# A change to a kernel

A Trainium2 kernel in raw Bass. Each change is traced through the code before it is run; then its result is given, and at the end why.

## The inputs

From the reference program:

~~~python
D_MODEL = 1024
BATCH = 1
SEQ = 512
DEPTH = 1
CTX_LEN = 256
GRID_W = 64
CHUNK = 64
N_DIR = 2
GLA_HEADS = 4
GLA_DK = 64
GLA_DV = 128
GLA_RANK = 16
GLA_TAU = 16.0
GLA_QK = GLA_HEADS * GLA_DK
GLA_V = GLA_HEADS * GLA_DV
GDN_HEADS = 4
GDN_DK = 128
GDN_DV = 128
GDN_QK = GDN_HEADS * GDN_DK
GDN_V = GDN_HEADS * GDN_DV
CONV_K = 3
CONV_CH = 2 * GDN_QK + GDN_V
EPS = 1e-6
SPLIT_SIZES = (GLA_QK, GLA_QK, GLA_V, GLA_V, N_DIR * GLA_RANK,
               GDN_QK, GDN_QK, GDN_V, GDN_V, N_DIR * GDN_HEADS, N_DIR * GDN_HEADS,
               2 * D_MODEL)
D_IN = sum(SPLIT_SIZES)
DEPTH_2 = 2
HEAD_DIM = 64
NSA_HEADS = 4
NSA_KV_HEADS = 1
CMP_LEN = 32
CMP_STRIDE = 16
CMP_HIDDEN = 128
SEL_BLOCK = 64
SEL_TOP = 16
NSA_WINDOW = 512
MLA_HEADS = 4
MLA_Q_RANK = 256
MLA_KV_RANK = 128
MLA_NOPE = 64
MLA_ROPE = 32
MLA_V = 64
ROPE_THETA = 10000.0
SWA_HEADS = 8
SWA_KV_HEADS = 1
SWA_WINDOW = 128
REL_BUCKETS = 32
REL_MAX_DIST = 512
N_BIAS_HEADS = NSA_HEADS + SWA_HEADS
NEG = -1e30
def setup_inputs(seed=0):
    out = dict(first_inputs(seed))
    for name, value in second_inputs(seed + 1).items():
        if name != "x":
            out[name + "_2"] = value
    return out
def setup_inputs(seed=0):
    import zlib
    import numpy as np
    out = dict(_drawn_inputs(seed))
    spreads = {}
    factors = {'c_ctx': 2.693,
     'gla_ub': 5.999,
     'gla_onorm': 4.464,
     'gdn_onorm': 4.427,
     'b_gate': 4.251,
     'mla_q_norm_2': 3.016,
     'swa_sinks_2': 6.147}
    for name, (base, spread) in spreads.items():
        noise = np.random.default_rng([zlib.crc32(name.encode()), seed]).standard_normal(out[name].shape)
        drawn = base * np.exp(spread * noise) if base else spread * noise
        out[name] = __import__('jax').numpy.asarray(drawn.astype(out[name].dtype))
    for name, factor in factors.items():
        out[name] = (out[name] * factor).astype(out[name].dtype)
    return out
~~~

## The kernel

This version passes the check below. Parts that the changes do not touch are left out, as marked.

~~~python
import itertools
import numpy as np
import concourse.bass as bass
from concourse import mybir
F32 = mybir.dt.float32
ACT = mybir.ActivationFunctionType
ALU = mybir.AluOpType
AX = mybir.AxisListType
EPS = 1e-6
NEG = -1e30
AQ, AK, AV, AG, ALR, BQ, BK, BV, BG, BB, MG = 0, 256, 512, 1024, 1536, 1568, 2080, 2592, 3104, 3616, 3632
N_Q, N_KV, N_G, M_CQ, M_CKV, M_KR, S_Q, S_KV, ZC = 0, 256, 640, 652, 908, 1036, 1068, 1580, 1708
C_ID, C_TRI, C_ONES, C_BLK, C_LVL, C_NST, C_INC, C_EYE, C_ROPE, C_OK, C_REV = 0, 128, 384, 512, 640, 1408, 1536, 1664, 1728, 1856, 1857
# ... lines 14 to 25 left out
    def mark(self, *name):
        self.at[name] = self.n
# ... lines 28 to 32 left out
        self.go, self.sem, self.count, self.seen = eng, sem, count, {}
    def wait_ge(self, sem, value):
        if value > self.seen.get(sem, 0):
            self.seen[sem] = value
            self.go.wait_ge(sem, value)
# ... lines 38 to 44 left out
        self.banks, self.k, self.ring, self.of, self.before, self.emptied = banks, 0, list(range(8)), {}, {}, {}
    def begin(self):
        self.k, self.ring, self.now = 0, list(range(8)), {}
    def take(self, t, *name, bank=None):
        b = bank
        if b is None:
            b = self.ring[self.k % len(self.ring)]
            self.k += 1
        if b in self.now:
            for sem, value in self.emptied.get(self.now[b], ()):
                t.wait_ge(sem, value)
        self.now[b] = name
        self.of[name] = b
        return self.banks[b]
    def __getitem__(self, name):
        return self.banks[self.of.get(name, 0)]
    def empty(self, sem, count, *name):
        self.emptied[name] = self.emptied.get(name, ()) + ((sem, count.n),)
def program(nc, I, out):
    nc_allow = nc.allow_non_contiguous_dma(reason="small strided loads")
    nc_allow.__enter__()
    sv, sa, sg, st = (nc.alloc_semaphore(f"{e}_finished") for e in ("vector", "scalar", "gpsimd", "tensor"))
    nv, na, ng, nt = Count(), Count(), Count(), Count()
    counts = {"v": (sv, nv), "a": (sa, na), "g": (sg, ng), "t": (st, nt)}
    def landing(name):
        return nc.alloc_semaphore(f"{name}_landed")
    def meet(e, where):
        e.wait_ge(sv, nv["at", where])
        e.wait_ge(sa, na["at", where])
        e.wait_ge(sg, ng["at", where])
# ... lines 75 to 77 left out
    TOT = 53184
    AR = nc.alloc_sbuf_tensor("AR", [128, TOT], F32)
# ... lines 80 to 85 left out
    ps = Banks([nc.alloc_psum_tensor(f"P{i}", [128, 512], F32) for i in range(8)])
    def mm(t, o, l, r, s, p):
        return t.matmul(o, l, r, start=s, stop=p, skip_group_check=True)
# ... lines 89 to 91 left out
    wl = []
# ... lines 93 to 100 left out
    def weights(t, k):
        t.wait_ge(s_ring[k % RS], 16 * sum(wparts(i) for i in range(k % RS, k + 1, RS)))
        return wviews(k)
    def load(s, k):
        if k >= RS:
            s.wait_ge(st, nt["weights", k - RS])
        for d, (src, t, n) in zip(wviews(k), wl[k]):
            c = 0
            for part in (src if isinstance(src, list) else [src]):
                w = part.shape[2]
                s.go.dma_start(d[:, :, c:c + w], part).then_inc(s_ring[k % RS], 16)
                c += w
    wmod_v = I["w_mod"][0].rearrange("(p t) n -> p t n", t=8)
    win_v = I["w_in"][0].rearrange("(t p) n -> p t n", p=128)
    def wm(c, n=512):
        return (wmod_v[:, :, c:c + n], 8, n)
    def wi(c, n=512):
        return (win_v[:, :, c:c + n], 8, n)
    wl += [[wi(AQ)], [wi(ALR, 32), wi(BB, 16)], [wi(AV)], [wi(AG)], [wi(BQ)], [wi(BK)], [wi(BV)], [wi(BG)]]
    wla_v = I["w_gla_out"][0].rearrange("(t p) n -> p t n", p=128)
# ... lines 121 to 129 stand in the diff
        w2 = I["w_in_2"][l].rearrange("(t p) n -> p t n", p=128)
        wo2 = I["w_out_2"][l].rearrange("(t p) n -> p t n", p=128)
        def cols(*parts):
            return ([w2[:, :, c:c + n] for c, n in parts], 8, sum(n for _, n in parts))
        wl.append([cols((N_Q, 256), (384, 64), (512, 64), (256, 128))])
        wl.append([cols((448, 64), (576, 64), (N_G, 12), (S_KV + 64, 64)), cols((S_KV, 64))])
        wl.append([cols((M_CQ, 416))])
        wl.append([cols((S_Q, 512))])
        for kv in range(2):
# ... lines 139 to 145 left out
    csv = cs.rearrange("p (t j) -> p t j", j=2)
# ... lines 147 to 152 left out
    nstrict, incl = ([cst[:, c + 64 * n:c + 64 * n + 64] for n in range(2)] for c in (C_NST, C_INC))
# ... lines 154 to 161 left out
    gt_bc = sb(1024)
    keep0 = top[0]
# ... lines 164 to 174 left out
    for name, _, k in ROWS:
        R[name] = nrows
        nrows += k
    def vc(name, k=0, w=1):
        return vec[:, R[name] + k:R[name] + k + w]
# ... lines 180 to 192 left out
    hT = sb(8 * 512).rearrange("p (t n) -> p t n", t=8)
# ... lines 194 to 198 left out
    def setup_s(s):
        s.go.dma_start(csv[:, :, 0], I["c"][0].rearrange("(p t) -> p t", t=8)).then_inc(s_c, 16)
        s.go.dma_start(csv[:, :, 1], I["c_ctx"].rearrange("(p t) -> p t", t=8)).then_inc(s_c, 16)
        s.go.dma_start(cst, I["consts"]).then_inc(s_cst, 16)
        for name, ap, k in ROWS:
            s.go.dma_start(stage[R[name]:R[name] + k, 0:128], ap).then_inc(s_rows, 16)
        s.go.dma_start(stage2[0:108, 0:128], I["gdn_conv"][0].rearrange("a b (m p) -> (a b m) p", p=128)).then_inc(s_rows, 16)
        s.go.dma_start(oh[0:33, 0:640], I["onehot"][:, 0:640]).then_inc(s_oh, 16)
        s.go.dma_start(oh[0:33, 640:1280], I["onehot"][:, 1024:1664]).then_inc(s_oh, 16)
        s.go.dma_start(rl[0:12, :], I["rel_bias_2"]).then_inc(s_rl, 16)
# ... lines 209 to 291 left out
            v.do.tensor_scalar(hT[:, m, :], ps["hT", m][:, :], modA[:, m:m + 1], modB[:, m:m + 1], ALU.mult, ALU.add).then_inc(sv, nv())
# ... lines 293 to 295 left out
        a.do.activation(o, x, ACT.Ln, bias=eps_c[0:x.shape[0], :], scale=scale).then_inc(sa, na())
        a.do.activation(o, o, ACT.Exp, bias=0.0, scale=-0.5).then_inc(sa, na())
    def setup_a(a):
        a.wait_ge(s_c, 32)
        a.do.activation(cs, cs, ACT.Silu, bias=0.0, scale=1.0).then_inc(sa, na("silu_c"))
# ... lines 301 to 316 left out
    gap_lo, gap_hi = keep0, keep0 + 6 * 1024 + 4096
    class Space:
        def __init__(self, a, b, hi):
            self.a, self.b, self.hi = a, b, hi
        def __call__(self, n):
            if self.a + n <= self.hi:
                self.a += n
                return AR[:, self.a - n:self.a]
            self.b += n
            assert self.b <= TOT, self.b
            return AR[:, self.b - n:self.b]
    def projT(t, p, w, c, m, lo, hi, name):
        hx = hT if lo else hC
        for t8 in range(8):
            x = mm(t.go, p[0:m, 0:hi - lo], w[:, t8, c:c + m], hx[:, t8, :], t8 == 0, t8 == 7)
        x.then_inc(st, nt(*name))
    def projN(t, p, w, c, n, a, name):
        hx, b = (hC, a) if a < 2 else (hT, a - 2)
        for t8 in range(8):
            x = mm(t.go, p[:, 0:n], hx[:, t8, 128 * b:128 * b + 128], w[:, t8, c:c + n], t8 == 0, t8 == 7)
        x.then_inc(st, nt(*name))
    M = Space(gap_lo, hT_end, gap_hi)
    yaT = M(2048).rearrange("p (h n) -> p h n", h=4)
# ... lines 340 to 362 left out
    SH = M(2048).rearrange("p (a c n) -> p a c n", a=2, c=8)
    rmf = rm.rearrange("p a n -> p (a n)")
    SP_ = rmf[:, 0:512].rearrange("p (a k n) -> p a k n", a=2, k=2)
# ... lines 366 to 412 left out
        ps.ring = [0, 1, 2, 3]
# ... lines 414 to 427 left out
        ps.ring = list(range(8))
# ... lines 429 to 438 left out
        for step in range(12):
# ... lines 440 to 502 left out
        v.do.scalar_tensor_tensor(out=u, in0=u, scalar=0.0, in1=u2, op0=ALU.max, op1=ALU.add).then_inc(sv, nv())
        v.do.scalar_tensor_tensor(out=glog, in0=u, scalar=-1.0, in1=tabs[:, 0:8].unsqueeze(1).to_broadcast([128, 6, 8]),
                                  op0=ALU.mult, op1=ALU.mult).then_inc(sv, nv())
# ... lines 506 to 532 left out
    def gla_sums_v(v, hp):
        qs = slice(2 * hp, 2 * hp + 2)
        v.wait_ge(sa, na["softplus"])
        v.do.scalar_tensor_tensor(out=U[:, qs, :], in0=U[:, qs, :], scalar=0.0, in1=E[:, qs, :], op0=ALU.min, op1=ALU.subtract).then_inc(sv, nv())
# ... lines 537 to 592 left out
    def gla_chain_v(v, hp):
# ... lines 594 to 597 left out
        for step in range(11):
            for n in range(2):
                c = step_of(n, step)
                nx = step_of(n, step + 1)
                dst = SH[:, n, nx - 4, :] if step >= 3 else SP_[:, n, step % 2, :]
# ... lines 603 to 631 left out
        a_.do.activation(u2, u, ACT.Abs, bias=0.0, scale=1.0).then_inc(sa, na())
        a_.do.activation(u2, u2, ACT.Exp, bias=0.0, scale=-1.0).then_inc(sa, na())
        a_.do.activation(u2, u2, ACT.Ln, bias=one_c, scale=1.0).then_inc(sa, na())
# ... lines 635 to 637 left out
        a_.do.activation(E, U, ACT.Abs, bias=0.0, scale=1.0).then_inc(sa, na())
        a_.do.activation(E, E, ACT.Exp, bias=0.0, scale=-1.0).then_inc(sa, na())
        a_.do.activation(E, E, ACT.Ln, bias=one_c, scale=1.0).then_inc(sa, na("softplus"))
# ... lines 641 to 677 left out
    def gla_ends_a(a_, hp):
        for n in range(2):
            a_.wait_ge(sv, nv["kx", hp, n])
            a_.do.activation(E[:, n, :], E[:, n, :], ACT.Exp, bias=0.0, scale=1.0 / 16).then_inc(sa, na("kd", hp, n))
            for a0, a1 in ((0, 4), (4, 6)):
# ... lines 683 to 685 left out
                a_.do.activation(KN[:, n, a0:a1, :], ps["kn", hp, n, a0][:, 0:128 * (a1 - a0)].rearrange("p (a n) -> p a n", n=128),
                                 ACT.Copy, bias=0.0, scale=1.0).then_inc(sa, na("kn", hp, n, a0))
                ps.empty(sa, na, "kn", hp, n, a0)
    def gla_out_a(a_, hp):
        for a in range(4):
            a_.wait_ge(st, nt["oa", hp, a])
            a_.do.activation(oA[:, a, 256 * hp:256 * hp + 256], ps["oa", hp, a][:, 0:256], ACT.Copy, bias=0.0, scale=1.0).then_inc(sa, na())
            ps.empty(sa, na, "oa", hp, a)
    def gla_g(g):
        meet(g, "setup")
        g.do.memset(up[0:32, :], 0.0).then_inc(sg, ng("up0"))
        g.do.memset(rm, 1.0).then_inc(sg, ng())
        g.do.memset(rm[:, 0, 0:768:64], 0.0).then_inc(sg, ng())
        g.do.memset(rm[:, 1, 63:768:64], 0.0).then_inc(sg, ng("rm"))
        g.do.memset(QP, 0.0).then_inc(sg, ng())
        g.do.memset(QE, 0.0).then_inc(sg, ng())
        g.do.memset(KI, 0.0).then_inc(sg, ng("zero"))
# ... lines 703 to 705 left out
    VT_ = Space(*mark2, gap_hi)
    KQ = VT_(5120).rearrange("p (h n) -> p h n", h=4)
    KT, QT = KQ[:, :, 0:768], KQ[:, :, 768:1280]
    oB = VT_(2048).rearrange("p (a n) -> p a n", a=4)
    VT_at = VT_.b
    VT = VT_(3072).rearrange("p (h n) -> p h n", h=4)
    assert VT_.b == VT_at + 3072
    gdm = (VT_.a, VT_.b)
    def head_norm_v(v, o, sq, s4, name):
# ... lines 715 to 717 left out
        v.do.tensor_reduce(s4, sv4, AX.X, ALU.add).then_inc(sv, nv("heads", name))
        v.wait_ge(sa, na["heads", name])
        v.do.tensor_tensor(sv4, ov.rearrange("p (k d) -> p k d", d=128), s4.unsqueeze(2).to_broadcast([128, 16, 128]), ALU.mult).then_inc(sv, nv())
# ... lines 721 to 736 left out
    def gated_a(a, yT, onorm, name):
        for h in range(4):
            a.wait_ge(st, nt["yT", name, h])
            a.do.activation(yT[:, h, :], ps["yT", name, h][:, :], ACT.Copy, bias=0.0, scale=onorm).then_inc(sa, na("y", name))
# ... lines 741 to 762 left out
    Cv = Space(*gdm, gap_hi)
    CI = Cv(1536).rearrange("p (b n) -> p b n", b=2)
    CO = Cv(1536).rearrange("p (b n) -> p b n", b=2)
# ... lines 766 to 775 stand in the diff
        w, = wviews(4)
        for m in range(12):
            if m % 4 == 0 and m:
                w, = weights(t, 4 + m // 4)
            if m >= 2:
                p = ps.take(t, "conv", m, 256)
                projT(t, p, w, 128 * (m % 4), 128, 256, 768, ("conv", m, 256))
# ... lines 783 to 787 left out
            if m == 9:
                for k in range(len(segs)):
                    t.wait_ge(sg, ng["square", k])
# ... lines 791 to 799 left out
    def conv_a(a):
        meet(a, "ya")
        def from_psum(m):
            b = m % 2
            mid = cvec[:, 48 + m:49 + m]
            for lo, hi in ((256, 768), (0, 256)) if m >= 4 else ((256, 768),):
                p = ps["conv", m, lo]
                a.wait_ge(st, nt["conv", m, lo])
                a.do.activation(CI[:, b, lo:hi], p[:, 0:hi - lo], ACT.Copy, bias=0.0, scale=1.0).then_inc(sa, na())
                a.do.activation(CO[:, b, lo:hi], p[:, 0:hi - lo], ACT.Copy, bias=0.0, scale=mid).then_inc(sa, na("taps", m))
                ps.empty(sa, na, "conv", m, lo)
        from_psum(0)
        for m in range(12):
# ... lines 813 to 816 left out
            a.do.activation((QT, KT, VT)[m // 4][:, m % 4, :], CO[:, m % 2, lo:768], ACT.Silu, bias=0.0, scale=1.0).then_inc(sa, na("silu", m))
# ... lines 818 to 830 left out
    def conv_v(v):
        meet(v, "ya")
        for m in range(12):
# ... lines 834 to 840 left out
            for i in range(3):
                for c in range(3):
# ... lines 843 to 847 left out
                    v.do.scalar_tensor_tensor(out=o_, in0=xi[:, r0 + i - 1:r1 + i - 1, c0 + c - 1:c1 + c - 1], scalar=tap(i, c), in1=o_,
                                              op0=ALU.mult, op1=ALU.add).then_inc(sv, nv("conv", m))
            if m >= 4:
                for c in (0, 2):
                    c0, c1 = max(0, 1 - c), min(256, 257 - c)
                    o_ = CO[:, b, c0:c1]
                    v.do.scalar_tensor_tensor(out=o_, in0=CI[:, b, c0 + c - 1:c1 + c - 1], scalar=tap(1, c), in1=o_,
                                              op0=ALU.mult, op1=ALU.add).then_inc(sv, nv("conv", m))
# ... lines 856 to 861 left out
    def conv_g(g):
        meet(g, "ya")
        for m in range(8):
            g.wait_ge(sa, na["silu", m])
            for k in squares_of(m):
                g.do.tensor_tensor(sqs[k], segs[k][0], segs[k][0], ALU.mult).then_inc(sg, ng("square", k))
        for k, (xv, sc) in enumerate(segs):
            if sc == 1.0:
                g.wait_ge(sa, na["l2", k])
                g.do.tensor_tensor(xv, xv, sqs[k], ALU.mult).then_inc(sg, ng())
        ng.mark("at", "conv")
    class Free:
        def __init__(self, *parts):
            self.parts = [list(x) for x in parts]
        def __call__(self, n):
            for x in self.parts:
                if x[1] - x[0] >= n:
                    x[0] += n
                    return AR[:, x[0] - n:x[0]]
            raise AssertionError(n)
# ... lines 882 to 906 stand in the diff
        return x.rearrange("p (b j) -> p b j", b=4)
    def blocks(x):
        return x.rearrange("p (h c j) -> p h c j", h=2, c=2)
    def over64(x):
        return x.unsqueeze(2).to_broadcast([128, 4, 64])
    def mask4(x):
        return x.unsqueeze(1).to_broadcast([128, 4, 64])
    def rows(h):
        return slice(64 * (h % 2), 64 * (h % 2) + 64)
    def blk_of(h, c, w=64):
# ... lines 917 to 929 stand in the diff
    def delta_t(t):
        meet(t, "conv")
        p = ps.take(t, "gam")
        pv = p[:, 0:144].rearrange("p (q n a h c) -> p q n a h c", q=3, n=2, a=6, h=2)
        for c in range(2):
            for n in range(2):
                for h2 in range(2):
# ... lines 937 to 941 left out
        for a in TILES:
# ... lines 943 to 951 left out
            x.then_inc(st, nt("kk", a))
# ... lines 953 to 958 left out
        banks = [itertools.cycle((2 * n, 2 * n + 1)) for n in range(2)]
# ... lines 960 to 966 left out
        def turn(n, k_):
            t.wait_ge(sg, ng["a", n, k_])
# ... lines 969 to 976 left out
        def main(n, k_, a):
            for k in range(1, 6):
                t.wait_ge(sv, nv["xt1", n, k_])
                t.wait_ge(sg, ng["x1", n, k_])
# ... lines 981 to 1003 left out
            t.wait_ge(sa, na["vN", a])
# ... lines 1005 to 1009 left out
            for h2 in range(2):
                if h2:
                    yield
                    t.wait_ge(st, nt["ww0", n, k_])
                for h, c in BLOCKS:
                    if h % 2 == h2:
                        b = 64 * (2 * h + c)
                        x = mm(t.go, p[:, b:b + 64], KNd[rows(h), a, blk_of(h, c, 128)], XG[n][rows(h), blk_of(h, c)], True, True)
                x.then_inc(st, nt("ww" if h2 else "ww0", n, k_))
# ... lines 1019 to 1051 stand in the diff
                    x.then_inc(st, nt("sn", n, i))
                yield
                yield
# ... lines 1055 to 1067 stand in the diff
        p = ps["gam",]
        pv = p[:, 0:144].rearrange("p (q n a k) -> p q n a k", q=3, n=2, a=6)
        v.wait_ge(st, nt["gam"])
        v.do.tensor_copy(gam, pv[:, 0]).then_inc(sv, nv("gam"))
        v.do.tensor_tensor(ed, pv[:, 1], gam, ALU.subtract).then_inc(sv, nv("ed"))
        v.do.tensor_copy(be, pv[:, 2]).then_inc(sv, nv("be"))
        v.wait_ge(sa, na["eg"])
        v.do.scalar_tensor_tensor(out=nbe, in0=eg, scalar=-1.0, in1=be, op0=ALU.mult, op1=ALU.mult).then_inc(sv, nv())
        ps.empty(sv, nv, "gam")
# ... lines 1077 to 1087 stand in the diff
            v.wait_ge(st, nt["pg", n, k_])
            if k_:
                v.wait_ge(sg, ng["aq", n, k_ - 1])
            v.do.tensor_tensor(b4(Ed[n]), b4(ps["pg", n, k_][:, 0:256]), over64(gam[:, n, ORDER[n][k_], :]), ALU.subtract).then_inc(sv, nv("d", n, k_))
            ps.empty(sv, nv, "pg", n, k_)
        def turn(n, k_):
# ... lines 1094 to 1096 left out
            v.do.tensor_tensor(b4(XX[n][:, 0:256]), b4(ps["aT", n, k_][:, 0:256]), mask4(level[n][0]), ALU.mult).then_inc(sv, nv("xt1", n, k_))
# ... lines 1098 to 1102 left out
        def main(n, k_, a):
            for k in range(1, 6):
                v.wait_ge(st, nt["y", n, k_, k])
                v.do.tensor_tensor(b4(YH[n]), b4(ps["y", n, k_, k][:, 0:256]), mask4(level[n][k]), ALU.mult).then_inc(sv, nv("yh", n, k_, k))
# ... lines 1107 to 1116 left out
            v.do.tensor_tensor(b4(XB[n]), xt, over64(be[:, n, a, :]), ALU.mult).then_inc(sv, nv("xb", n, k_))
            v.do.tensor_tensor(b4(XG[n]), xt, over64(nbe[:, n, a, :]), ALU.mult).then_inc(sv, nv("xg", n, k_))
            ps.empty(sv, nv, "xx", n, k_, 5)
            yield
            if k_ < 5:
                turn(n, k_ + 1)
            yield
            yield
# ... lines 1125 to 1132 stand in the diff
                u_, vn = blocks(Ud[n])[:, :, c, :], blocks(VN[n])[:, :, c, :]
                v.wait_ge(sa, na["uu", n, k_])
                if k_:
                    v.wait_ge(st, nt["chain", n, k_ - 1])
                if i == 0:
                    v.do.tensor_copy(vn, u_).then_inc(sv, nv("vn", n, i))
                else:
                    v.wait_ge(st, nt["ws", n, i])
                    v.do.tensor_tensor(vn, u_, ps["ws", n, i][:, 0:256].rearrange("p (h d) -> p h d", h=2), ALU.add).then_inc(sv, nv("vn", n, i))
# ... lines 1142 to 1148 stand in the diff
                    ps.empty(sv, nv, "qs", n, i)
                    if not first:
                        v.do.tensor_tensor(o, o, t_, ALU.add).then_inc(sv, nv())
# ... lines 1152 to 1158 stand in the diff
                    for h2 in range(2):
                        p = ps["sn", n, i, h2][:, 0:256].rearrange("p (h d) -> p h d", h=2)
# ... lines 1161 to 1167 stand in the diff
            if isx:
                o = blocks(oB[:, a - 2, :])
                v.wait_ge(st, nt["o2_", n, k_])
# ... lines 1171 to 1177 stand in the diff
        a_.wait_ge(sv, nv["gam"])
        a_.do.activation(eg, gam, ACT.Exp, bias=0.0, scale=1.0).then_inc(sa, na("eg"))
        a_.wait_ge(sv, nv["ed"])
        a_.do.activation(ed, ed, ACT.Exp, bias=0.0, scale=1.0).then_inc(sa, na("ed"))
        a_.wait_ge(st, nt["gam"])
        a_.wait_ge(sv, nv["be"])
# ... lines 1184 to 1188 left out
        def decay(n, k_):
            a_.wait_ge(sv, nv["d", n, k_])
            a_.do.activation(Ed[n], Ed[n], ACT.Abs, bias=0.0, scale=1.0).then_inc(sa, na())
            a_.do.activation(Ed[n], Ed[n], ACT.Exp, bias=0.0, scale=-1.0).then_inc(sa, na("e", n, k_))
        for a in TILES:
            for name, dst in (("kN", KNd), ("vN", VK)):
                a_.wait_ge(st, nt[name, a])
                a_.do.activation(dst[:, a, :], ps[name, a][:, :], ACT.Copy, bias=0.0, scale=1.0).then_inc(sa, na(name, a))
# ... lines 1197 to 1199 left out
        def main(n, k_, a):
            for k in range(1, 5):
                yield
                a_.wait_ge(st, nt["xx", n, k_, k])
                a_.do.activation(XX[n], ps["xx", n, k_, k][:, :], ACT.Copy, bias=0.0, scale=1.0).then_inc(sa, na("xx", n, k_, k))
# ... lines 1205 to 1213 left out
            a_.do.activation(Ud[n], ps["uu", n, k_][:, :], ACT.Copy, bias=0.0, scale=1.0).then_inc(sa, na("uu", n, k_))
            ps.empty(sa, na, "uu", n, k_)
            yield
            a_.wait_ge(st, nt["ww", n, k_])
            if k_:
                a_.wait_ge(st, nt["ws", n, 2 * k_ - 1])
# ... lines 1220 to 1226 stand in the diff
        g.wait_ge(sv, nv["be"])
# ... lines 1228 to 1256 stand in the diff
            lower(n, 0)
        for n in range(2):
            first_level(n, 0)
            queries(n, 0)
        def main(n, k_, a):
# ... lines 1262 to 1273 left out
            if k_:
                g.wait_ge(st, nt["sn", n, 2 * k_ - 1])
            edb = ed[:, n, a, :].rearrange("p (h c) -> p h c", h=2).unsqueeze(3).to_broadcast([128, 2, 2, 128])
            g.do.tensor_tensor(blocks(KD[n]), blocks(KNd[:, a, :]), edb, ALU.mult).then_inc(sg, ng("kd", n, k_))
            yield
            if k_ < 5:
# ... lines 1280 to 1295 stand in the diff
        ng.mark("at", "delta")
    Yb = Space(*gdm, gap_hi)
# ... lines 1298 to 1311 stand in the diff
            for a in range(4):
                for c in range(2):
                    x = t.go.transpose(p[:, 128 * a + 64 * c:128 * a + 64 * c + 64],
# ... lines 1315 to 1327 stand in the diff
        head_norm_v(v, oB, sqB, s4B, "b")
        nv.mark("y", "b")
        for h in range(4):
            v.wait_ge(sa, na["bg", h])
            v.wait_ge(st, nt["yT", "b", h])
# ... lines 1333 to 1414 stand in the diff
        ng.mark("at", "merge")
    XR = AR[:, gap_hi:gap_hi + 4096].rearrange("p (a n) -> p a n", a=4)
    fg = AR[:, TOT - 4096:TOT - 3072]
    tmp = AR[:, TOT - 1024:TOT]
    s4 = AR[:, TOT - 2048:TOT - 2044]
# ... lines 1420 to 1426 stand in the diff
    xnf = Tw(4096)
    SZ = xn
    bias_a = Tw(2560).rearrange("p (h n) -> p h n", h=5)
    bias_c = Tw(2048).rearrange("p (h n) -> p h n", h=8)
    two_mark = (Tw.a, Tw.b)
    def skewed(h, first, n):
        return bass.AP(tensor=brow_d.tensor, offset=640 * h + first, ap=[[1, 128], [1, n]])
    def bias_of(k):
        return (k if k < 4 else 12, 0, 512, bias_a[:, k, :]) if k < 5 else (k - 1, 256, 256, bias_c[:, k - 5, :])
    def wo_s(s):
        meet(s, "merge")
        for a in range(4):
            s.go.dma_start(XR[:, a, :], I["x"][0, 128 * a:128 * a + 128, :]).then_inc(s_xr, 16)
        s.go.dma_start(fg, I["final_g"].rearrange("(a n) -> a n", a=1).to_broadcast([128, 1024])).then_inc(s_fg, 16)
        for k in range(13):
            h, first, n, _ = bias_of(k)
            s.go.dma_start(skew[k][:, 0:n], skewed(h, first, n)).then_inc(s_skew, 16)
# ... lines 1444 to 1462 left out
    def wo_v(v):
# ... lines 1464 to 1466 left out
        for a in range(4):
            for j in range(2):
# ... lines 1469 to 1471 left out
                v.do.tensor_tensor(tmp[:, 0:512], ps["wo", a, j][:, :], gt_bc[:, 512 * j:512 * j + 512], ALU.mult).then_inc(sv, nv())
                ps.empty(sv, nv, "wo", a, j)
                xv = XR[:, a, 512 * j:512 * j + 512]
                v.do.tensor_tensor(xv, xv, tmp[:, 0:512], ALU.add).then_inc(sv, nv("x1", a))
# ... lines 1476 to 1478 left out
        for k in range(13):
            n, dst = bias_of(k)[2:]
            v.wait_ge(st, nt["bias", k])
            v.do.tensor_copy(dst, ps["bias", k][:, 0:n]).then_inc(sv, nv("bias"))
# ... lines 1483 to 1556 left out
        for t8 in range(8):
# ... lines 1558 to 1560 left out
        for t8 in range(8):
# ... lines 1562 to 1603 left out
        for kv in range(2):
# ... lines 1605 to 1662 left out
            v.do.tensor_scalar(hT2[:, m, :], ps["h2", l, m][:, :], vc("pre", 8 * l + m), None, ALU.mult).then_inc(sv, nv("h2", l))
# ... lines 1664 to 1668 left out
        for dst, r0 in ((KS, 0), (KW, 64)):
# ... lines 1670 to 1688 left out
        for kv in range(2):
# ... lines 1690 to 1741 left out
        for kv in range(2):
# ... lines 1743 to 1762 left out
        for kv in range(2):
# ... lines 1764 to 1823 left out
    def attn_t(t, l):
        meet(t, f"qkv{l}")
        ps.ring = [0, 1, 2, 3, 4, 5, 6]
# ... lines 1827 to 1849 left out
        def product(k):
# ... lines 1851 to 1860 left out
            for b in range(nb):
                kb = k0 // 128 + b
# ... lines 1863 to 1898 left out
        ps.ring = list(range(8))
# ... lines 1900 to 2086 left out
    with nc.Block() as block:
        @block.tensor
        def _(eng):
            run(tensor, eng, st, nt)
        @block.vector
        def _(eng):
            run(vector, eng, sv, nv)
        @block.scalar
        def _(eng):
            run(scalar, eng, sa, na)
        @block.gpsimd
        def _(eng):
            run(gpsimd, eng, sg, ng)
        @block.sync
        def _(eng):
# ... lines 2102 to 2157 left out
~~~

## The check

Each version is built for the chip and then run in the instruction-level simulator with its race detector on. The run must end, and the outputs must be finite and agree with the reference within bounds. A version can fail by a data race, a semaphore race, a deadlock, NaN or inf, wrong values, a read of memory that it has not written, or a refusal by the build. The simulator fills memory that was never written with NaN and refuses most reads of bytes that still belong to an earlier tile.

## Change 1, to the kernel above

~~~diff
--- before.py
+++ after.py
@@ -121,9 +121,8 @@
     wgd_v = I["w_gdn_out"][0].rearrange("(t p) n -> p t n", p=128)
     wo_v = I["w_o"][0].rearrange("(t p) n -> p t n", p=128)
     wl += [[wm(2048 + 512 * j)] for j in range(2)]
-    for j in range(2):
-        wl.append([(wla_v[:, :, 512 * j:512 * j + 512], 4, 512), (wgd_v[:, :, 512 * j:512 * j + 512], 4, 512)])
-        wl += [[wi(MG + 512 * j)], [wi(MG + 1024 + 512 * j)]]
+    wl += [[(wla_v, 4, 1024)], [wi(MG)], [wi(MG + 512)]]
+    wl += [[(wgd_v, 4, 1024)], [wi(MG + 1024)], [wi(MG + 1536)]]
     wl += [[(wo_v[:, :, 512 * j:512 * j + 512], 8, 512)] for j in range(2)]
     W2 = len(wl)
     for l in range(2):
@@ -766,10 +765,13 @@
     segs = [(X_[:, h, lo:hi], sc) for X_, L, sc in ((QT, 512, 128 ** -0.5), (KT, 768, 1.0)) for h in range(4)
             for lo, hi in ((0, 512), (512, 768)) if hi <= L]
     sqs = [Cv(x_.shape[1]) for x_, _ in segs]
+    s_bgt = landing("b_mod_gate")
     def squares_of(m):
         return (m,) if m < 4 else (2 * m - 4, 2 * m - 3)
     def conv_s(s):
-        for k in range(7, 11):
+        load(s, 7)
+        s.go.dma_start(gt_bc, I["b_mod"][0:1, 2048:3072].to_broadcast([128, 1024])).then_inc(s_bgt, 16)
+        for k in range(8, 15):
             load(s, k)
     def conv_t(t):
         meet(t, "ya")
@@ -882,25 +884,28 @@
     KQ_at = [mark2[0] + 1280 * h for h in range(4)]
     assert mark2[0] + 5120 + 2048 <= gap_hi
     gateB = [AR[:, TOT - 2048 + 512 * h:TOT - 1536 + 512 * h] for h in range(4)]
-    D = Free((gdm[0], gap_hi + 2048), (gdm[1], TOT - 2048))
+    merged = AR[:, TOT - 8192:TOT - 4096].rearrange("p (m n) -> p m n", m=8)
+    D = Free((gdm[0], gap_hi + 2048), (gdm[1], TOT - 8192), (TOT - 4096, TOT - 2048))
     gam, ed, eg, be, nbe = (D(48).rearrange("p (n a k) -> p n a k", n=2, a=6) for _ in range(5))
     decd = D(96).rearrange("p (n a h c) -> p n a h c", n=2, a=6, h=4)
     KNd = D(3072).rearrange("p (a n) -> p a n", a=6)
     VK = D(3072).rearrange("p (a n) -> p a n", a=6)
-    KKs = [D(1536).rearrange("p (a n) -> p a n", a=6) for n in range(2)]
-    KQm = [D(1024).rearrange("p (a n) -> p a n", a=4) for n in range(2)]
-    ST = [[D(512) for _ in range(2)] for n in range(2)]
-    D2 = Free((VT_at, VT_at + 3072), *((q, q + 768) for q in KQ_at), *D.parts, (keep0 - 1024, keep0))
+    KKr = D(1536).rearrange("p (a n) -> p a n", a=6)
+    KQr = D(1024).rearrange("p (a n) -> p a n", a=4)
+    S = [D(512).rearrange("p (h d) -> p h d", h=4) for n in range(2)]
+    D2 = Free((VT_at, VT_at + 3072), *((q, q + 768) for q in KQ_at), *D.parts)
     VN = [D2(512) for n in range(2)]
-    SD = [D2(512) for n in range(2)]
+    KB = [D2(256) for n in range(2)]
     AQd = [[D2(256) for b in range(2)] for n in range(2)]
     KD = [D2(512) for n in range(2)]
     Ud = [D2(512) for n in range(2)]
     WT = [D2(512) for n in range(2)]
     Ad = [[D2(256) for b in range(2)] for n in range(2)]
-    Ed, YH, XB, XG = ([D2(256) for n in range(2)] for _ in range(4))
-    OT2 = D2(512)
+    Ed, XB, XG = ([D2(256) for n in range(2)] for _ in range(3))
+    YH = XB
+    OT2 = D2(256)
     XX = [D2(512) for n in range(2)]
+    sgm = D2(1024).rearrange("p (m n) -> p m n", m=2)
     ORDER = [[0, 1, 2, 3, 4, 5], [1, 0, 5, 4, 3, 2]]
     FIRST = {2: 0, 3: 0, 4: 1, 5: 1}
     def b4(x):
@@ -917,13 +922,34 @@
         b = 2 * (h // 2) + c
         return slice(w * b, w * b + w)
     BLOCKS = [(h, c) for c in range(2) for h in range(4)]
-    def rounds(main, chain):
+    DENSE = [("gt", k) for k in range(2)] + [(x, m) for m in range(8) for x in ("mga", "pa")]
+    LONG = {"gt": 8, "mga": 8, "pa": 4}
+    def dense_of(k, step):
+        return 2 if step % 2 == 0 or k == 6 else 1
+    def rounds(main, chain, dense=None, late=None):
+        left = iter([(x, i) for x in DENSE for i in range(LONG[x[0]])])
+        ended = []
         for k in range(7):
             now = [main(n, k, ORDER[n][k]) for n in range(2)] if k < 6 else []
             now += [chain(n, k - 1, ORDER[n][k - 1]) for n in range(2)] if k else []
             for step in range(12):
                 for x in now:
                     next(x, None)
+                if late:
+                    for x in ended:
+                        late(*x)
+                ended = []
+                for _ in range(dense_of(k, step)):
+                    x, i = next(left, (None, 0))
+                    if x:
+                        if dense:
+                            dense(*x, i)
+                        if i == LONG[x[0]] - 1:
+                            ended.append(x)
+        if late:
+            for x in ended:
+                late(*x)
+        assert next(left, None) is None
     def chunk_of(n, half):
         return half if n == 0 else 1 - half
     TILES = [0, 1, 2, 5, 3, 4]
@@ -1019,33 +1045,32 @@
             yield
         def chain(n, k_, a):
             isx = a >= 2
-            wt = WT[n]
-            yield
-            yield
+            for _ in range(2 + n):
+                yield
             for half in range(2):
                 c = chunk_of(n, half)
                 i = 2 * k_ + half
-                S0 = ST[n][(i - 1) % 2]
                 if i:
                     t.wait_ge(sa, na["ww", n, k_])
                     t.wait_ge(sv, nv["state", n, i - 1])
-                    p = ps.take(t, "ws", n, i, bank=4 + n)
+                    p = ps.take(t, "ws", n, i, bank=4)
                     for h in range(4):
-                        x = mm(t.go, p[rows(h), 128 * (h // 2):128 * (h // 2) + 128], wt[:, 64 * (2 * h + c):64 * (2 * h + c) + 64],
-                               S0[:, 128 * h:128 * h + 128], True, True)
+                        x = mm(t.go, p[rows(h), 128 * (h // 2):128 * (h // 2) + 128], WT[n][:, 64 * (2 * h + c):64 * (2 * h + c) + 64],
+                               S[n][:, h, :], True, True)
                     x.then_inc(st, nt("ws", n, i))
                 if isx:
-                    p = ps.take(t, "qs", n, i, bank=6 + n)
+                    p = ps.take(t, "qs", n, i, bank=5)
                     for h in range(4):
                         q = 128 * a - 256 + 64 * c
-                        x = mm(t.go, p[rows(h), 128 * (h // 2):128 * (h // 2) + 128], QT[:, h, q:q + 64], S0[:, 128 * h:128 * h + 128], True, True)
+                        x = mm(t.go, p[rows(h), 128 * (h // 2):128 * (h // 2) + 128], QT[:, h, q:q + 64], S[n][:, h, :], True, True)
                     x.then_inc(st, nt("qs", n, i))
+                nt.mark("read", n, i)
                 yield
                 yield
                 if i < 11:
                     t.wait_ge(sv, nv["vn", n, i])
                     t.wait_ge(sg, ng["kd", n, k_])
-                    p = [ps.take(t, "sn", n, i, h2, bank=4 + 2 * h2 + n) for h2 in range(2)]
+                    p = [ps.take(t, "sn", n, i, h2, bank=4 + h2) for h2 in range(2)]
                     for h in range(4):
                         b = blk_of(h, c, 128)
                         x = mm(t.go, p[h % 2][:, 128 * (h // 2):128 * (h // 2) + 128], KD[n][rows(h), b], VN[n][rows(h), b], True, True)
@@ -1055,13 +1080,35 @@
             if isx:
                 t.wait_ge(sg, ng["aq", n, k_])
                 t.wait_ge(sv, nv["vn", n, 2 * k_ + 1])
-                p = ps.take(t, "o2_", n, k_, bank=4 + n)
+                p = ps.take(t, "o2_", n, k_, bank=4)
                 for h, c in BLOCKS:
                     x = mm(t.go, p[rows(h), blk_of(h, c, 128)], AQd[n][k_ % 2][rows(h), blk_of(h, c)], VN[n][rows(h), blk_of(h, c, 128)], True, True)
                 x.then_inc(st, nt("o2_", n, k_))
             nt.mark("chain", n, k_)
             yield
-        rounds(main, chain)
+        def dense(what, m, i):
+            b = 6 + DENSE.index((what, m)) % 2
+            if i == 0:
+                ps.take(t, what, m, bank=b)
+            p = ps.banks[b]
+            if what == "gt":
+                w, = weights(t, 8 + m)
+                x = mm(t.go, p[:, :], csv[:, i, 0:1].to_broadcast([128, 128]), w[:, i, :], i == 0, i == 7)
+            elif what == "mga":
+                w, = weights(t, 11 + m // 4)
+                x = mm(t.go, p[:, :], w[:, i, 128 * (m % 4):128 * (m % 4) + 128], hT[:, i, :], i == 0, i == 7)
+            else:
+                w, = weights(t, 10)
+                x = mm(t.go, p[:, :], w[:, i, 128 * m:128 * m + 128], yaT[:, i, :], i == 0, i == 3)
+            if i == LONG[what] - 1:
+                x.then_inc(st, nt(what, m))
+                if what == "gt":
+                    nt.mark("weights", 8 + m)
+                elif what == "mga" and m % 4 == 3:
+                    nt.mark("weights", 11 + m // 4)
+                elif what == "pa" and m == 7:
+                    nt.mark("weights", 10)
+        rounds(main, chain, dense)
         nt.mark("at", "delta")
     def delta_v(v):
         meet(v, "conv")
@@ -1077,11 +1124,9 @@
         for a in TILES:
             v.wait_ge(st, nt["kk", a])
             kv = ps["kk", a].rearrange("p (b s j) -> p b s j", b=4, s=2)
-            for n in range(2):
-                v.do.tensor_tensor(b4(KKs[n][:, a, :]), kv[:, :, 0, :], mask4(nstrict[n]), ALU.mult).then_inc(sv, nv("kks", a))
+            v.do.tensor_copy(b4(KKr[:, a, :]), kv[:, :, 0, :]).then_inc(sv, nv("kk", a))
             if a >= 2:
-                for n in range(2):
-                    v.do.tensor_tensor(b4(KQm[n][:, a - 2, :]), kv[:, :, 1, :], mask4(incl[n]), ALU.mult).then_inc(sv, nv("kqm", a))
+                v.do.tensor_copy(b4(KQr[:, a - 2, :]), kv[:, :, 1, :]).then_inc(sv, nv("kq", a))
             ps.empty(sv, nv, "kk", a)
         v.wait_ge(st, nt["vN", TILES[-1]])
         def decay(n, k_):
@@ -1125,8 +1170,8 @@
         def chain(n, k_, a):
             isx = a >= 2
             first = isx and FIRST[a] == n
-            yield
-            yield
+            for _ in range(2 + n):
+                yield
             for half in range(2):
                 c = chunk_of(n, half)
                 i = 2 * k_ + half
@@ -1142,7 +1187,7 @@
                     ps.empty(sv, nv, "ws", n, i)
                 if isx:
                     o = blocks(oB[:, a - 2, :])[:, :, c, :]
-                    t_ = o if first else OT2[:, 0:256].rearrange("p (h d) -> p h d", h=2)
+                    t_ = o if first else OT2.rearrange("p (h d) -> p h d", h=2)
                     egb = eg[:, n, a, c:4:2].unsqueeze(2).to_broadcast([128, 2, 128])
                     v.wait_ge(st, nt["qs", n, i])
                     v.do.tensor_tensor(t_, ps["qs", n, i][:, 0:256].rearrange("p (h d) -> p h d", h=2), egb, ALU.mult).then_inc(sv, nv())
@@ -1152,7 +1197,7 @@
                 yield
                 yield
                 if i < 11:
-                    dst = ST[n][i % 2].rearrange("p (h d) -> p h d", h=4)
+                    dst = S[n]
                     v.wait_ge(st, nt["sn", n, i])
                     if i:
                         v.wait_ge(sg, ng["sd", n, i])
@@ -1161,7 +1206,7 @@
                         if i == 0:
                             v.do.tensor_copy(dst[:, h2:4:2, :], p).then_inc(sv, nv("state", n, i))
                         else:
-                            v.do.tensor_tensor(dst[:, h2:4:2, :], p, SD[n].rearrange("p (h d) -> p h d", h=4)[:, h2:4:2, :], ALU.add).then_inc(sv, nv("state", n, i))
+                            v.do.tensor_tensor(dst[:, h2:4:2, :], p, dst[:, h2:4:2, :], ALU.add).then_inc(sv, nv("state", n, i))
                         ps.empty(sv, nv, "sn", n, i, h2)
                 yield
                 yield
@@ -1171,7 +1216,19 @@
                 v.do.tensor_tensor(o, o, blocks(ps["o2_", n, k_][:, :]), ALU.add).then_inc(sv, nv())
                 ps.empty(sv, nv, "o2_", n, k_)
             yield
-        rounds(main, chain)
+        def late(what, m):
+            if what == "gt":
+                v.wait_ge(s_bgt, 16)
+                v.wait_ge(st, nt["gt", m])
+                gv = gt_bc[:, 512 * m:512 * m + 512]
+                v.do.tensor_tensor(gv, gv, ps["gt", m][:, :], ALU.add).then_inc(sv, nv("gt"))
+                ps.empty(sv, nv, "gt", m)
+            elif what == "pa":
+                v.wait_ge(st, nt["pa", m])
+                v.wait_ge(sa, na["mga", m])
+                v.do.tensor_tensor(merged[:, m, :], ps["pa", m][:, :], sgm[:, m % 2, :], ALU.mult).then_inc(sv, nv("pa", m))
+                ps.empty(sv, nv, "pa", m)
+        rounds(main, chain, None, late)
         nv.mark("at", "delta")
     def delta_a(a_):
         meet(a_, "conv")
@@ -1220,7 +1277,14 @@
             a_.do.activation(WT[n], ps["ww", n, k_][:, :], ACT.Copy, bias=0.0, scale=1.0).then_inc(sa, na("ww", n, k_))
             ps.empty(sa, na, "ww", n, k_)
             yield
-        rounds(main, lambda n, k_, a: iter(()))
+        def late(what, m):
+            if what == "mga":
+                a_.wait_ge(st, nt["mga", m])
+                if m >= 2:
+                    a_.wait_ge(sv, nv["pa", m - 2])
+                a_.do.activation(sgm[:, m % 2, :], ps["mga", m][:, :], ACT.Sigmoid, bias=vc("bgate", m), scale=1.0).then_inc(sa, na("mga", m))
+                ps.empty(sa, na, "mga", m)
+        rounds(main, lambda n, k_, a: iter(()), None, late)
         na.mark("at", "delta")
     def delta_g(g):
         meet(g, "conv")
@@ -1228,29 +1292,31 @@
         g.wait_ge(sa, na["dec"])
         def keys(n, k_):
             a = ORDER[n][k_]
-            kb = KKs[n][:, a, :]
-            g.wait_ge(sv, nv["kks", a])
-            g.do.tensor_tensor(b4(kb), b4(kb), over64(be[:, n, a, :]), ALU.mult).then_inc(sg, ng())
+            g.wait_ge(sv, nv["kk", a])
+            g.do.tensor_tensor(b4(KB[n]), b4(KKr[:, a, :]), mask4(nstrict[n]), ALU.mult).then_inc(sg, ng())
+            g.do.tensor_tensor(b4(KB[n]), b4(KB[n]), over64(be[:, n, a, :]), ALU.mult).then_inc(sg, ng())
         def lower(n, k_):
-            a = ORDER[n][k_]
             m = Ad[n][k_ % 2]
             g.wait_ge(sa, na["e", n, k_])
             if k_ >= 2:
                 g.wait_ge(st, nt["y", n, k_ - 2, 5])
-            g.do.tensor_tensor(m, KKs[n][:, a, :], Ed[n], ALU.mult).then_inc(sg, ng())
+            g.do.tensor_tensor(m, KB[n], Ed[n], ALU.mult).then_inc(sg, ng())
             g.do.tensor_tensor(b4(m), b4(m), mask4(eye), ALU.add).then_inc(sg, ng("a", n, k_))
         def queries(n, k_):
             a = ORDER[n][k_]
             if a >= 2:
-                g.wait_ge(sv, nv["kqm", a])
+                aq = AQd[n][k_ % 2]
+                g.wait_ge(sv, nv["kq", a])
                 if k_ >= 4:
                     g.wait_ge(st, nt["chain", n, k_ - 2])
-                g.do.tensor_tensor(AQd[n][k_ % 2], KQm[n][:, a - 2, :], Ed[n], ALU.mult).then_inc(sg, ng("aq", n, k_))
+                g.do.tensor_tensor(aq, KQr[:, a - 2, :], Ed[n], ALU.mult).then_inc(sg, ng())
+                g.do.tensor_tensor(b4(aq), b4(aq), mask4(incl[n]), ALU.mult).then_inc(sg, ng("aq", n, k_))
             ng.mark("aq", n, k_)
         def first_level(n, k_):
             if k_:
                 g.wait_ge(st, nt["xx", n, k_ - 1, 5])
             g.do.tensor_tensor(b4(XX[n][:, 256:512]), b4(Ad[n][k_ % 2]), mask4(level[1 - n][0]), ALU.mult).then_inc(sg, ng("x1", n, k_))
+        g.wait_ge(st, nt["vN", TILES[-1]])
         for n in range(2):
             keys(n, 0)
         for n in range(2):
@@ -1280,16 +1346,16 @@
                 queries(n, k_ + 1)
             yield
         def chain(n, k_, a):
-            yield
-            yield
+            for _ in range(2 + n):
+                yield
             for half in range(2):
                 c = chunk_of(n, half)
                 i = 2 * k_ + half
                 if 0 < i < 11:
-                    S0 = ST[n][(i - 1) % 2]
                     g.wait_ge(sv, nv["state", n, i - 1])
+                    g.wait_ge(st, nt["read", n, i])
                     dv = decd[:, n, a, :, c:c + 1].to_broadcast([128, 4, 128])
-                    g.do.tensor_tensor(SD[n].rearrange("p (h d) -> p h d", h=4), S0.rearrange("p (h d) -> p h d", h=4), dv, ALU.mult).then_inc(sg, ng("sd", n, i))
+                    g.do.tensor_tensor(S[n], S[n], dv, ALU.mult).then_inc(sg, ng("sd", n, i))
                 for _ in range(4):
                     yield
         rounds(main, chain)
@@ -1298,14 +1364,15 @@
     ybT = Yb(2048).rearrange("p (h n) -> p h n", h=4)
     mark3 = (Yb.a, Yb.b)
     sqB, s4B = Yb(2048), Yb(16)
-    s_bgt = landing("b_mod_gate")
     def yb_s(s):
         meet(s, "delta")
-        s.go.dma_start(gt_bc, I["b_mod"][0:1, 2048:3072].to_broadcast([128, 1024])).then_inc(s_bgt, 16)
-        for k in range(11, 13):
-            load(s, k)
     def yb_t(t):
         meet(t, "delta")
+        w, = weights(t, 14)
+        for m in range(4):
+            p = ps.take(t, "mgb", m)
+            projT(t, p, w, 128 * m, 128, 256, 768, ("mgb", m))
+        nt.mark("weights", 14)
         t.wait_ge(sv, nv["y", "b"])
         for h in range(4):
             p = ps.take(t, "yT", "b", h)
@@ -1315,13 +1382,6 @@
                                        sqB[rows(h), 512 * a + 256 * (h // 2) + 128 * c:512 * a + 256 * (h // 2) + 128 * c + 128],
                                        ident[rows(h), rows(h)])
             x.then_inc(st, nt("yT", "b", h))
-        for k in range(2):
-            w, = weights(t, 8 + k)
-            p = ps.take(t, "gt", k)
-            for t8 in range(8):
-                x = mm(t.go, p[:, :], csv[:, t8, 0:1].to_broadcast([128, 128]), w[:, t8, :], t8 == 0, t8 == 7)
-            x.then_inc(st, nt("gt", k))
-            nt.mark("weights", 8 + k)
         nt.mark("at", "yb")
     def yb_v(v):
         meet(v, "delta")
@@ -1333,82 +1393,56 @@
             v.do.scalar_tensor_tensor(out=ybT[:, h, :], in0=ps["yT", "b", h][:, :], scalar=vc("gon"), in1=gateB[h],
                                       op0=ALU.mult, op1=ALU.mult).then_inc(sv, nv())
             ps.empty(sv, nv, "yT", "b", h)
-        for k in range(2):
-            v.wait_ge(s_bgt, 16)
-            v.wait_ge(st, nt["gt", k])
-            gv = gt_bc[:, 512 * k:512 * k + 512]
-            v.do.tensor_tensor(gv, gv, ps["gt", k][:, :], ALU.add).then_inc(sv, nv())
-            ps.empty(sv, nv, "gt", k)
         nv.mark("at", "yb")
     def yb_a(a_):
         meet(a_, "delta")
         head_norm_a(a_, s4B, "b")
+        for m in range(4):
+            gate_b(a_, m)
         na.mark("at", "yb")
     def yb_g(g):
         meet(g, "delta")
         ng.mark("at", "yb")
     Mg = Space(*mark3, gap_hi)
-    merged = Mg(4096).rearrange("p (m n) -> p m n", m=8)
     skew_at = Mg.b
-    gpart = Mg(2048).rearrange("p (m n) -> p m n", m=4)
-    sgm = Mg(1024).rearrange("p (m n) -> p m n", m=2)
+    sgb = Mg(4096).rearrange("p (m n) -> p m n", m=8)
+    assert Mg.b <= TOT - 8192
+    gpart = AR[:, TOT - 4096:TOT - 3072].rearrange("p (m n) -> p m n", m=2)
     def merge_s(s):
-        for k in range(13, 18):
+        for k in range(15, 18):
             load(s, k)
     def merge_t(t):
         meet(t, "yb")
-        for j in range(2):
-            wyt = weights(t, 10 + 3 * j)
-            for m in range(4):
-                for half in range(2):
-                    y = (yaT, ybT)[half]
-                    p = ps.take(t, "part", j, m, half)
-                    for h in range(4):
-                        x = mm(t.go, p[:, :], wyt[half][:, h, 128 * m:128 * m + 128], y[:, h, :], h == 0, h == 3)
-                    x.then_inc(st, nt("part", j, m, half))
-            nt.mark("weights", 10 + 3 * j)
-            for half in range(2):
-                w, = weights(t, 11 + 3 * j + half)
-                for m in range(4):
-                    p = ps.take(t, "mg", j, half, m)
-                    projT(t, p, w, 128 * m, 128, 256, 768, ("mg", j, half, m))
-                nt.mark("weights", 11 + 3 * j + half)
+        w, = weights(t, 15)
+        for m in range(4, 8):
+            p = ps.take(t, "mgb", m)
+            projT(t, p, w, 128 * (m - 4), 128, 256, 768, ("mgb", m))
+        nt.mark("weights", 15)
+        w, = weights(t, 13)
+        for m in range(8):
+            p = ps.take(t, "pb", m)
+            for h in range(4):
+                x = mm(t.go, p[:, :], w[:, h, 128 * m:128 * m + 128], ybT[:, h, :], h == 0, h == 3)
+            x.then_inc(st, nt("pb", m))
+        nt.mark("weights", 13)
         nt.mark("at", "merge")
+    def gate_b(a, m):
+        a.wait_ge(st, nt["mgb", m])
+        a.do.activation(sgb[:, m, :], ps["mgb", m][:, :], ACT.Sigmoid, bias=vc("bgate", 8 + m), scale=1.0).then_inc(sa, na("mgb", m))
+        ps.empty(sa, na, "mgb", m)
     def merge_a(a):
         meet(a, "yb")
-        for j in range(2):
-            for m in range(4):
-                a.wait_ge(st, nt["part", j, m, 0])
-                a.do.activation(merged[:, 4 * j + m, :], ps["part", j, m, 0][:, :], ACT.Copy, bias=0.0, scale=1.0).then_inc(sa, na())
-                ps.empty(sa, na, "part", j, m, 0)
-                a.wait_ge(st, nt["part", j, m, 1])
-                if j:
-                    a.wait_ge(sv, nv["merged", 0, 3])
-                a.do.activation(gpart[:, m, :], ps["part", j, m, 1][:, :], ACT.Copy, bias=0.0, scale=1.0).then_inc(sa, na())
-                ps.empty(sa, na, "part", j, m, 1)
-            for half in range(2):
-                for m in range(4):
-                    i = 8 * j + 4 * half + m
-                    a.wait_ge(st, nt["mg", j, half, m])
-                    if i >= 2:
-                        a.wait_ge(sv, nv["gated", i - 2])
-                    a.do.activation(sgm[:, m % 2, :], ps["mg", j, half, m][:, :], ACT.Sigmoid, bias=vc("bgate", 8 * half + 4 * j + m),
-                                    scale=1.0).then_inc(sa, na("sig", i))
-                    ps.empty(sa, na, "mg", j, half, m)
+        for m in range(4, 8):
+            gate_b(a, m)
         na.mark("at", "merge")
     def merge_v(v):
         meet(v, "yb")
-        for j in range(2):
-            for half in range(2):
-                for m in range(4):
-                    i = 8 * j + 4 * half + m
-                    mv = merged[:, 4 * j + m, :]
-                    v.wait_ge(sa, na["sig", i])
-                    if half == 0:
-                        v.do.tensor_tensor(mv, mv, sgm[:, m % 2, :], ALU.mult).then_inc(sv, nv("gated", i))
-                    else:
-                        v.do.tensor_tensor(gpart[:, m, :], gpart[:, m, :], sgm[:, m % 2, :], ALU.mult).then_inc(sv, nv("gated", i))
-                        v.do.tensor_tensor(mv, mv, gpart[:, m, :], ALU.add).then_inc(sv, nv("merged", j, m))
+        for m in range(8):
+            v.wait_ge(sa, na["mgb", m])
+            v.wait_ge(st, nt["pb", m])
+            v.do.tensor_tensor(gpart[:, m % 2, :], ps["pb", m][:, :], sgb[:, m, :], ALU.mult).then_inc(sv, nv("pb", m))
+            ps.empty(sv, nv, "pb", m)
+            v.do.tensor_tensor(merged[:, m, :], merged[:, m, :], gpart[:, m % 2, :], ALU.add).then_inc(sv, nv())
         nv.mark("at", "merge")
     def merge_g(g):
         meet(g, "yb")
@@ -1420,7 +1454,7 @@
     xn = AR[:, keep0 + 4096:keep0 + 8192].rearrange("p (a n) -> p a n", a=4)
     nsm = cst[:, C_LVL:C_LVL + 4]
     skew = [AR[:, skew_at + 512 * k:skew_at + 512 * k + 512] for k in range(13)]
-    assert skew_at + 6656 <= TOT - 4096
+    assert skew_at + 6656 <= TOT - 8192
     s_xr, s_fg, s_skew = landing("residual"), landing("final_g"), landing("skewed")
     Tw = Space(keep0, gap_hi + 4096, gap_hi)
     hT2 = Tw(4096).rearrange("p (t n) -> p t n", t=8)
~~~

### Trace

1. Hunks in order, without judgement.
 - `wl`: entries 10 to 15 become wla, MG, MG+512, wgd, MG+1024, MG+1536. The count stays at 18.
 - conv_s: `load(s, 7)`, a DMA into `gt_bc` on `s_bgt`, then loads 8 to 14.
 - Layout: `merged` moves to TOT-8192..TOT-4096. KKs/KQm become raw `KKr`/`KQr`, ST/SD become one `S[n]`, `YH = XB`, `KB` is new, and `sgm` moves into the delta scratch.
 - `rounds`: gains `dense` and `late`.
 - Chain: shifted by n steps. Banks 4 and 5 serve both directions, and dense work takes 6 and 7.
 - delta_v, delta_a, delta_g: raw copies, late gates, masks on gpsimd, in-place decay of `S[n]`.
 - yb: gt work is removed, and four `mgb` products and `gate_b` are added.
 - merge: new `sgb`, a moved and smaller `gpart`, and a shorter chain of work. The skew assert changes.

2. Weights. (wla_v, 4, 1024) holds 4096 columns, the same as 8 × 512. Dense order is gt 0, gt 1, then mga m and pa m. `weights(t, 8 + m)`, 11 + m // 4 and 10 name the right entries. RS is in omitted lines. With RS = 3, load 11 waits for weights 8, load 12 for 9, load 13 for 10 (marked at pa 7) and load 14 for 11. Tensor needs 12 at mga 4, before anything behind load 13. Merge uses 15 and then 13: load 15 waits for 12, load 16 for 13. No cycle appears.

3. Dense count. Pieces: 2·8 + 8·(8+4) = 112. Slots: each of rounds 0 to 5 gives 6·2 + 6·1 = 18, so 108, and round 6 gives 24, in total 132. The final assertion `next(left, None) is None` holds. The last four pieces (pa 7) fall in steps 0 and 1 of round 6, and `late` follows one step later.

4. Dense banks. `b = 6 + DENSE.index((what, m)) % 2`: gt 0 is 6, gt 1 is 7, every mga is 6, every pa is 7. Could the take of mga m stall on a gate that scalar reaches later? mga m-1 ended four pieces earlier. At two per step that is at least two steps, and its `late` is one step after its end. pa m starts eight pieces after pa m-1. `sgm[:, m % 2, :]` is rewritten after `sv, nv["pa", m - 2]`. That closes it.

5. Chain banks. Direction 0 acts at steps 2, 4, 6, 8, 10; direction 1 at 3, 5, 7, 9, 11. Twelve steps hold both. Bank 4 sees ws(0), ws(1), sn(0), sn(1) and, at the end, `o2_` of each direction, each take waiting for vector's `ps.empty` of the chain tile before it. Bank 5 does the same with qs and sn half 1. The scalar and gpsimd waits on `ws`/`sn` of 2k-1 now reach steps 7 and 9 for n = 1. The step positions of those mains are partly omitted, so this is not settled either way.

6. Single state `S[n]`. For i = 1: tensor waits for state 0, reads S for ws, then marks `read`. gpsimd waits for `nv["state", n, i - 1]` and `nt["read", n, i]` and multiplies in place. Vector waits for sn and `ng["sd", n, i]` and adds. Tensor's next read waits for state 1. At i = 0 there is no read, because `if i:` skips ws, and the first tiles are 0 and 1 (isx false), which skips qs. At i = 11 nothing writes. Closed.

7. `YH = XB`. The XB write comes after the level 5 product that read YH. The next YH write waits for y of the next tile, issued after uu. The Trainium skill (TensorE) says that matmuls complete in program order. Closed. `KB` is written and read by gpsimd only, and its first write sits after `g.wait_ge(st, nt["vN", TILES[-1]])`, so the old K and V bytes are finished with.

8. `gt_bc` is no longer in D2's parts, so the early DMA is not overwritten by delta scratch. Any earlier users of it would be in omitted lines. `merged` is cut out of D by (gdm[1], TOT-8192). The totals need keep0, which is not printed. The skew bound is unchanged: the start drops by 4096 and so does the limit.

9. yb buffers. `mark3 = (Yb.a, Yb.b)` is taken after `ybT` and before `sqB, s4B = Yb(2048), Yb(16)`. Then `Mg = Space(*mark3, gap_hi)` restarts at that mark, and now `sgb = Mg(4096)`. Formerly every Mg buffer was written after `meet(..., "yb")`. Is sgb written earlier now? Yes: yb_a calls `gate_b(a_, m)` for m = 0..3, inside yb.

10. Do the addresses really overlap? VT went to the b side, since `assert VT_.b == VT_at + 3072` holds, so the gap had fewer than 3072 columns left at gdm[0].
 - If 2048 or more were left, ybT takes them, under 1024 remain, and sqB goes to b at mark3[1].
 - If fewer were left, ybT goes to b, and sqB again starts at mark3[1].
 - sgb (4096) never fits in the gap, so it also starts at mark3[1].
 In both cases sgb[:, 0:4, :] is exactly the 2048 columns of sqB.

11. Does anything order the two users? Tensor in yb: products mgb 0..3 with `("mgb", m)`, then `t.wait_ge(sv, nv["y", "b"])`, then transposes reading `sqB[rows(h), ...]`. Scalar: `head_norm_a`, then `gate_b`, whose printed wait is `a.wait_ge(st, nt["mgb", m])`. That count is reached before any transpose. head_norm_a follows the vector sums, but vector then waits for `na["heads", name]` and writes the normalised heads, and scalar's gate write is tied to neither that write nor the transposes. The reverse does not hold either: `nv["y","b"]` and the transposes wait for no `na["mgb", m]`. The wait for `bg` in yb_v concerns old gates.

12. Trip m = 0: once tensor reaches mgb 0, scalar writes sigmoid values over the first 512 columns of sqB while vector fills the same columns or tensor transposes them. All four gates conflict this way. The 16-column s4B lies elsewhere, or past these 2048 columns, and does not matter here.

13. Remaining merge. `gpart[:, m % 2, :]` is written and consumed by vector alone. mgb 4..7 land above sqB after the yb meeting. pb waits for `nt["pb", m]`. Nothing further is found.

14. Ranking. The sgb/sqB overlap follows from the printed allocations, and no printed wait orders scalar's write against the vector write or the tensor read, so it is met on every schedule. The doubts of steps 5 and 8 (a wait cycle, space) are only possible. The same overlap would also corrupt values or lose gates, but the race detector should see unordered accesses first. The forecast is a data race in yb between `gate_b` on `sgb[:, 0:4]` and the accesses to `sqB`.

Verdict before the run: it fails with a data race (chance of passing: 6 in 100).

### Result

The version failed with a data race.

~~~text
RaceCondition: Single-core race (core 0)
WRITE(AR) without proper synchronization with prior op WRITE(AR) which is DVE instruction #544, but this WRITE is only synchronized with DVE instructions through #543.
Prior Instruction I-7658 : DVE TensorTensor wait:S[vector_finished]>=543 out=[dt.float32@AR_set+37004:[[53184, 128], [1, 2048]]] in=[dt.float32@AR_set+22764:[[53184, 128], [1, 2048]], dt.float32@AR_set+24812:[[53184, 128], [1, 16], [0, 128]]] op=AluOpType.mult  update:S[vector_finished]++1
Current Instruction I-10448 : ACT Activation wait:S[scalar_finished]>=292 out=[dt.float32@AR_set+37004:[[53184, 128], [1, 512]]] in=[dt.float32@P5_set:[[512, 128], [1, 512]], dt.float32@AR_set+14336:[[53184, 128], [1, 1]], 1, 0] func=ActivationFunctionType.Sigmoid  update:S[scalar_finished]++1
  F
~~~

## Trying a fix

Steps 9 to 12 found it: DVE #544 writes all 2048 columns of `sqB` at 37004, and the Sigmoid from P5 is `gate_b` writing `sgb[:, 0, :]` at 37004. Giving `sgb` columns past `sqB` separates all four early gates without delaying them.

~~~diff
--- before.py
+++ after.py
@@ -1406,6 +1406,6 @@
     Mg = Space(*mark3, gap_hi)
     skew_at = Mg.b
-    sgb = Mg(4096).rearrange("p (m n) -> p m n", m=8)
-    assert Mg.b <= TOT - 8192
+    sgb = Yb(4096).rearrange("p (m n) -> p m n", m=8)
+    assert Yb.b <= TOT - 8192
     gpart = AR[:, TOT - 4096:TOT - 3072].rearrange("p (m n) -> p m n", m=2)
     def merge_s(s):
~~~

`sqB` ends at 39052 and `sgb` then takes 39052 to 43148, below `merged` at 44992, so the assertion holds. These columns were delta scratch, finished at the delta meeting. `skew_at` stays 37004, and the skew loads follow the merge meeting. No wait is added, so no cycle arises from the patch. The risk is a later fault in merge or a left-out line that the first race hid. Chance of passing: 85 in 100.

The patched version passed the check.

The pass is the simulator's; the patched version was not run on a chip. The patch cures the fault with separate bytes. It adds no wait, so the early gates keep their overlap with the head norm, and it gives up only the reuse of `sqB`'s 2048 columns for gates. No hunk was tested alone.

## Why change 1 failed

The deciding rule is stated by the Trainium skill (architecture overview): engines run in parallel and are ordered only by semaphores. Two engines that touch the same bytes, at least one of them writing, therefore need a semaphore path between them, or separate bytes. Before the change, `meet(..., "yb")` protected the reused columns, since each buffer of `Mg` was written after it. The hazard is real on a chip too: heads or gates could be overwritten (not run).

The trace in hindsight. The trace's forecast was right. Steps 9 to 12 decided it, and the message shows their first pair, vector's write against gate 0. The counts hold: 112 pieces, 108 slots before round 6 and 132 in all, chain steps 2 to 10 and 3 to 11. Step 2 assumed RS = 3, and step 7 relied on left-out lines for the last read of `YH`. Steps 5 and 8 stayed open; the patched version keeps those lines and passes, which settles both for the simulator. The message also places `s4B` at 24812, directly after `oB`, so `ybT` took the b side, the second case of step 10.

To carry over. When a write is moved into an earlier phase, check whether its buffer was allocated from a mark that reuses that phase's scratch, and whether its waits cover the scratch's last write and last read.
